# A change to a kernel

A Trainium2 kernel in raw Bass. Each change is traced through the code before it is run; then its result is given, and at the end why.

## The inputs

From the reference program:

~~~python
D_MODEL = 1024
BATCH = 1
SEQ = 256
DEPTH = 2
N_META = 16
BLOCK = 128
META_PAD = BLOCK - N_META
RMS_EPS = 1e-6
NEG_INF = -1e30
LRU_WIDTH = D_MODEL // 2
LRU_HEADS = 8
LRU_BLOCK_W = LRU_WIDTH // LRU_HEADS
CONV_W = 4
LRU_C = 8.0
ATT_HEADS = 8
ATT_KV_HEADS = 2
ATT_HEAD_DIM = 64
WINDOW = 128
ROPE_THETA = 500000.0
ROT_DIM = ATT_HEAD_DIM // 4
Q_WIDTH = ATT_HEADS * ATT_HEAD_DIM
KV_WIDTH = ATT_KV_HEADS * ATT_HEAD_DIM
AB_IN_WIDTH = 2 * LRU_WIDTH + Q_WIDTH + 2 * KV_WIDTH
AB_OUT_WIDTH = LRU_WIDTH + Q_WIDTH
SPLIT_AB = (LRU_WIDTH, 2 * LRU_WIDTH, 2 * LRU_WIDTH + Q_WIDTH, 2 * LRU_WIDTH + Q_WIDTH + KV_WIDTH)
RET_HEADS = 4
RET_QK_DIM = D_MODEL // RET_HEADS
RET_V_DIM = 2 * D_MODEL // RET_HEADS
RET_THETA = 10000.0
RET_IN_WIDTH = 6 * D_MODEL
SPLIT_RET = (D_MODEL, 2 * D_MODEL, 4 * D_MODEL)
D_FF = -(-8 * D_MODEL // (3 * 256)) * 256
F32 = jnp.float32
HEAD_DIM = 64
ROT_DIM_2 = HEAD_DIM // 4
DIFF_HEADS = 4
DIFF_VDIM = 2 * HEAD_DIM
SB_HEADS = 8
def setup_inputs(seed=0):
    out = dict(first_inputs(seed))
    for name, value in second_inputs(seed + 1).items():
        if name != "x":
            out[name + "_2"] = value
    return out
def setup_inputs(seed=0):
    import zlib
    import numpy as np
    out = dict(_drawn_inputs(seed))
    spreads = {}
    factors = {'mix_norm_ab': 2.922,
     'lru_b_a': 27.203,
     'lru_b_i': 8.0,
     'q_norm': 8.0,
     'k_norm': 8.0,
     'attn_sinks': 200.0,
     'lam_q1_2': 2.756,
     'diff_norm_g_2': 65.484,
     'g_ffn1_pre_2': 17.481,
     'g_ffn1_post_2': 109.022,
     'g_mix_post_2': 60.013,
     'g_ffn2_pre_2': 18.774,
     'g_ffn2_post_2': 139.637,
     'mix_norm_ret': 26.409,
     'ffn_norm': 5.404,
     'w_moba_o_2': 3.43,
     'g_mix_pre_2': 3.689}
    for name, (base, spread) in spreads.items():
        noise = np.random.default_rng([zlib.crc32(name.encode()), seed]).standard_normal(out[name].shape)
        drawn = base * np.exp(spread * noise) if base else spread * noise
        out[name] = __import__('jax').numpy.asarray(drawn.astype(out[name].dtype))
    for name, factor in factors.items():
        out[name] = (out[name] * factor).astype(out[name].dtype)
    return out
~~~

## The kernel

This version passes the check below. Parts that the changes do not touch are left out, as marked.

~~~python
import math
from contextlib import ExitStack
import numpy as np
import concourse.bass as bass
from concourse import mybir
F32 = mybir.dt.float32
F32R = mybir.dt.float32r
ALU = mybir.AluOpType
ACT = mybir.ActivationFunctionType
AX = mybir.AxisListType
P = 128
D = 1024
KT = D // P
META = 16
SEQ = 256
T1 = SEQ + META
T2 = SEQ
FF = 2816
NFF = FF // P
# ... lines 20 to 22 left out
SLOTS = 4
AHEAD = 2
CH = 2048
# ... lines 26 to 29 left out
TOK = [(0, META), (META, META + P), (META + P, T1)]
C_ID, C_TRI, C_ONE, C_PERM, C_NEGC, C_NEGT = (i * P for i in range(6))
# ... lines 32 to 35 left out
C_W = C_RC + 64
# ... lines 37 to 40 left out
G_MIX0, G_FFN, G_RET, G_CW, G_CB, G_BA, G_BI, G_LAM, G_QN, G_KN = 0, 8, 24, 32, 48, 52, 56, 60, 64, 65
NA = 66
G2 = NA
G_DG = G2 + 96
NB = 98
def tables():
# ... lines 47 to 49 left out
    row, col = a[:, None], a[None, :]
# ... lines 51 to 60 left out
    half = ROT // 2
# ... lines 62 to 107 left out
def build_program(nc, a):
    es = ExitStack()
    with es:
# ... lines 111 to 119 left out
        w_lo = place("w_lo", [P, SLOTS, CH], F32R, raw_at)
        w_hi, _ = new("w_hi", [P, SLOTS, CH], F32R)
        hT, _ = new("hT", [P, KT, T1])
        xn_hi, xn_at = new("xn_hi", [P, KT * T1], F32R)
        xn_lo, _ = new("xn_lo", [P, KT * T1], F32R)
        act_hi, a_at = new("act_hi", [P, NFF * T1], F32R)
        act_lo, _ = new("act_lo", [P, NFF * T1], F32R)
        _, y_at = new("Y", [P, 48 * T1])
        cst, _ = new("cst", [P, C_W])
        gcol, _ = new("gcol", [P, NA + NB])
        sacc, _ = new("sacc", [P, T1])
        std, _ = new("std", [P, T1])
        rstd, _ = new("rstd", [P, T1])
        hsq, _ = new("hsq", [P, 2, T1])
        misc, _ = new("misc", [P, 16])
        tokc, _ = new("tokc", [P, 16])
        rs1, _ = new("rs1", [P, 2, T1])
        mask_r, _ = new("mask_r", [P, 4, P], F32R)
# ... lines 138 to 150 left out
        x_nat, va, vb = layer_map(y_at, [("x_nat", [P, 3, D]), ("va", [P, P]), ("vb", [P, P])], y_end)
        out_sb, = layer_map(y_at, [("out_sb", [P, 2, D])], y_end)
        y0, e0, pt0, pts0, lru_w, c0, xsq, lamv, lamc = layer_map(y_at, [("y0", [P, 10, T1]), ("e0", [P, 8, 432]), ("pt0", [P, 4, 384]),
                                                           ("pts0", [P, T1]), ("lru_w", [P, 8, P]), ("c0", [P, M_W]), ("xsq", [P, D]), ("lamv", [P, 4, 2 * 64]), ("lamc", [P, 8])], y_end)
        xp, xc, la, li, lt, n0sq, vn0, rt0, rsw, kf, sm0, lam0, hr0, f0, hx0, dg, x3, sk8 = layer_map(
# ... lines 156 to 159 left out
        ssx, sdx, rx, r2x = (x3[:, n, :] for n in range(4))
        la2 = xp[:, :, 0:T1]
# ... lines 162 to 171 left out
        mo_hi, mo_lo = ([place(f"mo_{part}{x}", [P, 4 * T2], F32R, (qn_at, vn2_at, e2_at)[x] + q * 16 * T2) for x in range(3)]
                        for q, part in enumerate(("hi", "lo")))
        rsT = [rstd[:, 0:T1], rstd[:, 0:T2]]
# ... lines 175 to 177 left out
        ps = es.enter_context(nc.psum_tensor("banks", [P, 8 * 512], F32))
        def bank(b, n=1):
            return ps[:, b * 512:(b + n) * 512].rearrange("p (b c) -> p b c", c=512)
        ident, tri, ones = cst[:, C_ID:C_ID + P], cst[:, C_TRI:C_TRI + P], cst[:, C_ONE:C_ONE + P]
        perm, negc, negt = cst[:, C_PERM:C_PERM + P], cst[:, C_NEGC:C_NEGC + P], cst[:, C_NEGT:C_NEGT + P]
        ident_r, negc_r, negt_r, band_r = (mask_r[:, n, :] for n in range(4))
        sgn = cst[:, C_SGN:C_SGN + 384]
        eps_c, zero_c, one_c, qg8 = misc[:, 0:1], misc[:, 1:2], misc[:, 2:3], misc[:, 3:4]
        nlam = [misc[:, 4 + l:5 + l] for l in range(2)]
        sinks = misc[:, 8:16]
# ... lines 188 to 197 stand in the diff
            sem(name)
        raw_in = [S[f"raw{j}"] for j in range(4)]
        def chain(e, name):
            count = counts.setdefault(name, [0])
            def link(ins):
                count[0] += 1
                ins.then_inc(S[name], 1)
                e.wait_ge(S[name], count[0])
            return link
# ... lines 207 to 217 left out
        def load(e, n0, i, src, shape):
            if n0 >= SLOTS:
                e.wait_ge(S["pe_chunk"], n0 - SLOTS + 1 + 4 * i)
            kt, c = shape
            dst = raw[:, n0 % SLOTS, 0:kt * c].rearrange("p (k c) -> p k c", c=c)
            e.dma_start(dst, src).then_inc(raw_in[n0 % SLOTS], 16)
        def split_hi(n0, i):
            if n0 >= CHUNKS:
                return
            nc.scalar.wait_ge(raw_in[n0 % SLOTS], 16 * (n0 // SLOTS + 1) + 16 * i)
            if isinstance(i, int) and n0 in BOTH:
                nc.scalar.wait_ge(S[f"raw_up{BOTH.index(n0) % 2}"], 16 * (BOTH.index(n0) // 2 + 1))
            nc.scalar.activation(w_hi[:, n0 % SLOTS, :], raw[:, n0 % SLOTS, :], ACT.Copy).then_inc(S["w_hi"], 1)
        def split_lo(n0, i):
            if n0 >= CHUNKS:
                return
            nc.vector.wait_ge(S["w_hi"], n0 + 1 + 4 * i)
            nc.vector.tensor_tensor(w_lo[:, n0 % SLOTS, :], raw[:, n0 % SLOTS, :], w_hi[:, n0 % SLOTS, :].bitcast(F32),
                                    ALU.subtract).then_inc(S["w_lo"], 1)
# ... lines 237 to 242 left out
        def pe_narrow(e, n0, i, k0, t, first=None, halves=(0, 1)):
            e.wait_ge(S["w_lo"], n0 + 1 + 4 * i)
# ... lines 245 to 252 left out
            if 1 in halves:
                last.then_inc(S["pe_chunk"], 1)
        def pe_wide(e, n0, k, chunks, xh, xl, t, xt0=0, i=0, ready=None, free=None, order=range(8)):
            e.wait_ge(S["w_lo"], n0 + 1 + 4 * i)
            for m in order:
# ... lines 258 to 270 left out
                if k == chunks - 1 and m != 7:
                    last.then_inc(S["pe_tile"], 1)
            last.then_inc(S["pe_chunk"], 1)
        def wait_tile(e, w, m):
            name = WIDE[w]
            if m < 7:
                e.wait_ge(S["pe_tile"], 7 * w + m + 1)
            else:
                e.wait_ge(S["pe_chunk"], BASE[name] + dict(PLAN)[name])
        pe, act, dve, pool, sp = nc.tensor, nc.scalar, nc.vector, nc.gpsimd, nc.sync
# ... lines 281 to 288 left out
        def pool_sumsq(s, pi, t):
            for kt in range(KT):
                pool.wait_ge(S["hsq"], 8 * (pi - 1) + kt + 1)
                if kt == 0:
                    if s:
                        pool.wait_ge(S["stat"], s)
                    pool.tensor_copy(sacc[:, 0:t], hsq[:, 0, 0:t]).then_inc(S["hacc"], 1)
                else:
                    pool.wait_ge(S["hacc"], 8 * (pi - 1) + kt)
                    pool.tensor_tensor(sacc[:, 0:t], sacc[:, 0:t], hsq[:, kt % 2, 0:t], ALU.add).then_inc(S["hacc"], 1)
        def pe_stat(name, value, t):
            pe.wait_ge(S[name], value)
            pe.matmul(ps[:, 7 * 512:7 * 512 + t], ones, sacc[:, 0:t], start=True, stop=True).then_inc(S["stat"], 1)
        def act_std(s, t):
            act.wait_ge(S["stat"], s + 1)
            act.activation(std[:, 0:t], ps[:, 7 * 512:7 * 512 + t], ACT.Sqrt, bias=eps_c, scale=1.0 / D).then_inc(S["std"], 1)
        def dve_rstd(s, t):
            dve.wait_ge(S["std"], s + 1)
            dve.reciprocal(rstd[:, 0:t], std[:, 0:t]).then_inc(S["rstd"], 1)
            dve.wait_ge(S["rstd"], s + 1)
        def act_fill(pi, g0, base, off, t):
            for kt in range(KT):
                act.wait_ge(S["h_ready"], 8 * pi + kt + 1)
                if kt == 6:
                    act.wait_ge(S["pe_chunk"], base)
                act.activation(xn_hi[:, kt * t:(kt + 1) * t], hv(kt, off, t), ACT.Copy,
                               scale=gcol[:, g0 + kt:g0 + kt + 1]).then_inc(S["xh"], 1)
                if pi > 1 or kt >= 2:
                    act.wait_ge(S["hacc"], 8 * (pi - 1) + kt - 1)
                act.activation(hsq[:, kt % 2, 0:t], hv(kt, off, t), ACT.Square).then_inc(S["hsq"], 1)
        def dve_fill(f, kt, g0, off, t):
            dve.wait_ge(S["xh"], 8 * f + kt + 1)
            c = slice(kt * t, (kt + 1) * t)
            dve.scalar_tensor_tensor(out=xn_lo[:, c], in0=hv(kt, off, t), scalar=gcol[:, g0 + kt:g0 + kt + 1],
                                     in1=xn_hi[:, c].bitcast(F32), op0=ALU.mult, op1=ALU.subtract).then_inc(S["xl"], 1)
        def dve_residual(w, fill=None):
            for m in range(KT):
                wait_tile(dve, w, m)
                dve.tensor_tensor(hT[:, m, :], hT[:, m, :], ps[:, m * 512:m * 512 + T1], ALU.add).then_inc(S["h_ready"], 1)
# ... lines 328 to 344 left out
        def fill_wait(f, kt, tb):
            if f == 2:
                pe.wait_ge(S["xl"], 8 * 4 + kt + 1)
            else:
                pe.wait_ge(S["x2l"], 16 * (3 * ((f - 2) // 2) + 2 * (f % 2) - 1) + 8 * tb + kt + 1)
# ... lines 350 to 356 left out
        def pe_turn(j, tb, b):
            for half, done in enumerate(("yva", "yvd")):
# ... lines 359 to 363 left out
                ins.then_inc(S["yT"], 1)
        def pe_xffn(f, j):
            fi, base, dn = f - 2, BASE[f"gu{f}"], BASE[f"dn{f}"]
            def quarter(n0, u, q, tb, fill):
                b, slot = ring(f, u) + tb, n0 % SLOTS
                pe.wait_ge(S["w_lo"], n0 + 1)
# ... lines 370 to 419 left out
            a0, _, a1, _ = down_banks(f)
# ... lines 421 to 554 left out
        def dve_post(j, banks, turned, gy, g0, ahead=None):
            def leave(tb):
                a = banks[tb] * 512
                dve.wait_ge(S["ymm"] if tb == 0 else S["pe_chunk"], j + 1 if tb == 0 else POST_END[j])
                dve.wait_ge(S["yst"], 2 * j + tb + 1)
                dve.reciprocal(yrstd[:, tb:tb + 1], ystd[:, tb:tb + 1]).then_inc(S["yrs"], 1)
                dve.wait_ge(S["yrs"], 2 * j + tb + 1)
                dve.tensor_scalar(ysb[:, tb, 512:1024], ps[:, a:a + 512], yrstd[:, tb:tb + 1], None, ALU.mult).then_inc(S["yvd"], 1)
            def add(kt, tb):
                dve.wait_ge(S["yT"], 4 * j + 2 * tb + kt // 4 + 1)
                b = turned[2 * tb + kt // 4] * 512 + (kt % 4) * P
                dve.scalar_tensor_tensor(out=hcol(kt, tb), in0=ps[:, b:b + P], scalar=gcol[:, gy + kt:gy + kt + 1], in1=hcol(kt, tb),
                                         op0=ALU.mult, op1=ALU.add).then_inc(S["h2"], 1)
            def fill_lo(kt, tb):
                if g0 is None:
                    return
                dve.wait_ge(S["x2h"], 16 * j + 8 * tb + kt + 1)
                dve.scalar_tensor_tensor(out=tok(xn_lo, kt, tb), in0=hcol(kt, tb), scalar=gcol[:, g0 + kt:g0 + kt + 1],
                                         in1=tok(xn_hi, kt, tb).bitcast(F32), op0=ALU.mult, op1=ALU.subtract).then_inc(S["x2l"], 1)
# ... lines 574 to 588 left out
        def pool_fill(j, s):
            pool.wait_ge(S["x2l"], 16 * j + 16)
            pool.wait_ge(S["sq2"], 4 * j + 4)
            pool.tensor_tensor(sq4[:, :, 0:512], sq4[:, :, 0:512], sq4[:, :, 512:1024], ALU.add).then_inc(S["sa2"], 1)
            pool.wait_ge(S["sa2"], 3 * j + 1)
            pool.tensor_tensor(sq4[:, :, 0:256], sq4[:, :, 0:256], sq4[:, :, 256:512], ALU.add).then_inc(S["sa2"], 1)
            pool.wait_ge(S["sa2"], 3 * j + 2)
            pool.wait_ge(S["stat"], s)
            pool.tensor_tensor(sacc[:, 0:T2].rearrange("p (n t) -> p n t", t=P), sq4[:, :, 0:128], sq4[:, :, 128:256],
                               ALU.add).then_inc(S["sa2"], 1)
        def sp_xffn(f, w_gate, w_up, w_dn):
# ... lines 600 to 606 left out
            for q in range(2):
                n0 = base + 20 + q
                sp.wait_ge(S["pe_chunk"], n0 - SLOTS + 1)
                both = raw[:, n0 % SLOTS, :].rearrange("p (k c) -> p k c", c=512)
                sp.dma_start(both[:, :, 0:256], gv[:, 4 * q:4 * q + 4, 2560:2816]).then_inc(raw_in[n0 % SLOTS], 16)
                sp.dma_start(both[:, :, 256:512], uv[:, 4 * q:4 * q + 4, 2560:2816]).then_inc(S[f"raw_up{q}"], 16)
# ... lines 613 to 632 left out
        def dve_ffn(f, s, t):
            rs = rstd[:, 0:t]
            def gu(n0, i, k0):
# ... lines 636 to 641 left out
                if k0 % 2 == 0:
                    if c >= 2:
                        dve.wait_ge(S["al"], NPAIR * f + c - 1 + 2 * i)
                    dve.wait_ge(S["pe_chunk"], n0 + 1 + 4 * i)
                    dve.tensor_tensor(g, bank(0, 2)[:, :, 0:t], rep(rs, 2, t), ALU.mult).then_inc(S["g1"], 1)
                else:
                    dve.wait_ge(S["pe_chunk"], n0 + 1 + 4 * i)
# ... lines 649 to 671 left out
        def pool_ffn(f, t):
            rs = rep(rstd[:, 0:t], 2, t)
            def pair(c, i):
# ... lines 675 to 685 left out
                pool.tensor_tensor(lo, g, hi.bitcast(F32), ALU.subtract).then_inc(S["al"], 1)
# ... lines 687 to 707 left out
        va_rows = [(G_MIX0, a["mix_norm_ab"], 8), (G_FFN, a["ffn_norm"], 16), (G_RET, a["mix_norm_ret"], 8),
                   (G_CW, a["lru_conv_w"][0], 16), (G_CB, a["lru_conv_b"], 4), (G_BA, a["lru_b_a"].rearrange("a h w -> a (h w)"), 4),
                   (G_BI, a["lru_b_i"].rearrange("a h w -> a (h w)"), 4), (G_LAM, a["lru_lambda"], 4)]
        vb_rows = [(16 * n, a[g], 16) for n, g in enumerate(
# ... lines 712 to 717 left out
        def sp_in0(k):
            n0 = BASE["in0"] + k
            if n0 >= SLOTS:
                sp.wait_ge(S["pe_chunk"], n0 - SLOTS + 1)
            dst = raw[:, n0 % SLOTS, :].rearrange("p (k c) -> p k c", c=256)
            if k in (3, 5):
                v = a["ab_w_in"][0].rearrange("(k p) c -> p k c", p=P)
                for n in range(4):
                    m, kv = n // 2, n % 2
                    c = 1024 + 256 * kv + 64 * (k - 3) + 64 * m
                    sp.dma_start(dst[:, :, 64 * n:64 * n + 64], v[:, :, c:c + 64]).then_inc(S["raw_q" if k == 3 else "raw_r"] if n else raw_in[n0 % SLOTS], 16)
            elif k == 0:
                sp.dma_start(dst[:, 0:4, :], in0_cols(k)[:, 0:4, :]).then_inc(raw_in[n0 % SLOTS], 16)
                sp.dma_start(dst[:, 4:8, :], in0_cols(k)[:, 4:8, :]).then_inc(S["raw_h"], 16)
            else:
# ... lines 733 to 741 stand in the diff
            for row, src, rows in vb_rows:
                sp.dma_start(vb[row:row + rows, :], src.rearrange("l (k p) -> (l k) p", p=P)).then_inc(S["in_vb"], 16)
            for k in range(2, 7):
                sp_in0(k)
# ... lines 746 to 756 stand in the diff
                act.wait_ge(landed, 16)
                c = slice(1024 * half, 1024 * half + 1024)
# ... lines 759 to 777 stand in the diff
            pool.dma_start(c0[:, :], tab_m).then_inc(S["in_lru"], 16)
            pool.wait_ge(S["memz"], 2)
            for n, name in enumerate(("lru_w_a", "lru_w_i")):
                for half in range(2):
# ... lines 782 to 788 stand in the diff
            pool.wait_ge(S["in_lru"], 16 * 10)
# ... lines 790 to 806 stand in the diff
            link(dve.memset(misc[:, 0:1], EPS))
            link(dve.memset(misc[:, 2:3], 1.0))
            link(dve.memset(hr0[:, :, :], 1.0))
            link(dve.memset(sm0[:, :, :, :], 0.0))
            dve.memset(ssx, 1.0).then_inc(S["memd"], 1)
            def token_tile(kt):
                dve.wait_ge(S["xT"], kt + 1)
                dve.tensor_copy(hT[:, kt, :], ps[:, kt * 512:kt * 512 + T1]).then_inc(S["h_ready"], 1)
            def first_lo(half, name, done):
# ... lines 816 to 833 stand in the diff
            for n, (lo, hi) in enumerate(TOK):
                ins = dve.tensor_scalar(dg[0:hi - lo, n, 0:hi - lo], ident[0:hi - lo, 0:hi - lo], rx[0:hi - lo, n:n + 1], None, ALU.mult)
            ins.then_inc(S["dgr"], 1)
            dve.wait_ge(S["vecT"], 2)
            dve.tensor_copy(gcol[:, NA:NA + NB], ps[:, 7 * 512:7 * 512 + NB]).then_inc(S["gains"], 1)
            dve.wait_ge(S["gains"], 2)
            for n in (1, 5):
                c = gcol[:, G2 + 16 * n:G2 + 16 * n + 16]
                link(dve.tensor_scalar(c, c, 0.5, None, ALU.mult))
            for l in range(2):
                c = gcol[:, G_DG + l:G_DG + l + 1]
                link(dve.tensor_scalar(c, c, 1.0 - LAM_INIT[l], None, ALU.mult))
        Q0T, KRT, VT = 4, 8, 9
        TCOLS = ((0, 16, META), (16, 160, P), (160, 432, P))
        GROUP_BANKS = ((4, 5, 6, 7), (0, 1, 2, 3))
        def sp_in(name, w, peel, loops, tail):
            v = w.rearrange("(k p) c -> p k c", p=P)
            def narrow(n0, i, k0):
                src = v[:, :, k0 * 256:k0 * 256 + 256] if isinstance(i, int) else v[:, :, bass.ds(k0 * 256 + i * 1024, 256)]
                load(sp, n0, i, src, (KT, 256))
            sweep(sp, BASE[name], 0, peel, loops, tail, narrow)
        def sp_out0():
# ... lines 856 to 859 left out
            for k in range(2, 4):
                n0 = base + k
                sp.wait_ge(S["pe_chunk"], n0 - SLOTS + 1)
                for kv, landed in enumerate((raw_in[n0 % SLOTS], S[f"raw_up{k - 2}"])):
                    r = 512 + 256 * kv + 128 * (k - 2)
                    dst = raw[64 * kv:64 * kv + 64, n0 % SLOTS, :].rearrange("p (j c) -> p j c", c=D)
                    sp.dma_start(dst, w[r:r + 128, :].rearrange("(j d) c -> d j c", d=64)).then_inc(landed, 16)
# ... lines 867 to 873 left out
        def pe_l0():
            base = BASE["in0"]
            def half(k, m):
                n0, slot = base + k, (base + k) % SLOTS
                pe.wait_ge(S["w_lo"], n0 + 1)
                out = ps[:, (2 * (k % 2) + m) * 512:(2 * (k % 2) + m) * 512 + T1]
                for kt in range(KT):
                    w = slice(kt * 256 + m * P, kt * 256 + (m + 1) * P)
                    wh, wl = w_hi[:, slot, w], w_lo[:, slot, w]
                    xh, xl = xn_hi[:, kt * T1:(kt + 1) * T1], xn_lo[:, kt * T1:(kt + 1) * T1]
                    pe.matmul(out, wh, xh, start=(kt == 0), stop=False)
                    pe.matmul(out, wh, xl, start=False, stop=False)
                    last = pe.matmul(out, wl, xh, start=False, stop=(kt == KT - 1))
                if m:
                    last.then_inc(S["pe_chunk"], 1)
# ... lines 889 to 893 left out
            def squares(j0, j1, at, first):
# ... lines 895 to 901 left out
                ins.then_inc(S["sqm0"], 1)
            def gates(kt):
                pe.wait_ge(S["xcd"], kt + 1)
                if kt >= 2:
                    pe.wait_ge(S["lru_r"], kt - 1)
                b = (4 + 2 * (kt % 2)) * 512
                mm(ps[:, b:b + T1], lru_w[:, kt, :], xc[:, kt, :], True, True)
                mm(ps[:, b + 512:b + 512 + T1], lru_w[:, 4 + kt, :], xc[:, kt, :], True, True).then_inc(S["gate_mm"], 1)
            def scores(g):
# ... lines 911 to 928 left out
                ins.then_inc(S["sc0"], 1)
            def turn_p(g):
# ... lines 931 to 936 left out
                for s in range(4):
                    e, r = e0[:, 4 * g + s, :], slice(32 * s, 32 * s + 32)
                    mm(ps[r, bs[0] + 384:bs[0] + 512], e[:, 16:48], ident, True)
                    mm(ps[r, bs[1] + 384:bs[1] + 512], e[:, 160:192], ident, True)
                    ins = mm(ps[r, bs[2] + 384:bs[2] + 400], e[0:META, 0:32], ident[0:META, 0:META], True, True)
                ins.then_inc(S["tr0"], 1)
            def attend(g):
                pe.wait_ge(S["ptd"], g + 1)
                pe.wait_ge(S["pta"], g + 1)
                pe.wait_ge(S["vn0"], 1)
                for pair in range(2):
                    b = GROUP_BANKS[g][pair] * 512
                    for step in range(3):
                        for kv in range(2):
                            s = 2 * pair + kv
                            out, vc = ps[64 * kv:64 * kv + 64, b:b + T1], slice(64 * kv, 64 * kv + 64)
                            r = slice(32 * s, 32 * s + META)
                            if step == 0:
                                mm(out, vn0[r, 0, vc], pts0[r, :], True)
                            elif step == 1:
                                mm(out[:, META:T1], vn0[:, 1, vc], pt0[:, s, 0:256])
                            else:
                                ins = mm(out[:, META + P:T1], vn0[:, 2, vc], pt0[:, s, 256:384], False, True)
                ins.then_inc(S["pv0"], 1)
# ... lines 961 to 974 stand in the diff
            for n in (1, 2, 0):
                lo, hi = TOK[n]
                ins = mm(ps[:, 7 * 512 + lo:7 * 512 + hi], ones[0:hi - lo, :], dg[0:hi - lo, n, 0:hi - lo], n == 1, n == 0)
            ins.then_inc(S["rbc"], 1)
            half(1, 1)
            pe.wait_ge(S["ed"], 1)
            half(2, 0)
            half(2, 1)
            pe.wait_ge(S["in_lru"], 16 * 10)
            gates(0)
            pe.wait_ge(S["rcp0"], 1)
            gates(1)
            pe.wait_ge(S["ed"], 2)
            half(3, 0)
            gates(2)
            gates(3)
            half(3, 1)
            pe.wait_ge(S["lru_r"], 4)
            pe.wait_ge(S["ea"], 1)
            pe.wait_ge(S["ed"], 3)
            swap((KRT,), 4).then_inc(S["perm0"], 1)
            squares(4, 5, 6 * 512, True)
            for s in range(4):
# ... lines 998 to 1004 stand in the diff
            pe.wait_ge(S["kd0"], 1)
            swap((Q0T, Q0T + 1), 4).then_inc(S["perm0"], 1)
            pe.wait_ge(S["hrs"], 1)
            squares(0, 2, 6 * 512, True)
            half(4, 1)
            pe.wait_ge(S["kd0"], 2)
# ... lines 1011 to 1020 stand in the diff
            half(5, 1)
            pe.wait_ge(S["ed"], 4)
            half(6, 0)
            pe.wait_ge(S["ed"], 6)
            swap((Q0T + 2, Q0T + 3), 2).then_inc(S["perm0"], 1)
            pe.wait_ge(S["ea"], 3)
# ... lines 1027 to 1033 stand in the diff
            out0 = BASE["out0"]
            def out(k, ms):
                n0, slot = out0 + k, (out0 + k) % SLOTS
                pe.wait_ge(S["w_lo"], n0 + 1)
                if k < 2:
                    pe.wait_ge(S["yrnn"], 1)
                else:
                    pe.wait_ge(S["xcat_l"], k - 1)
                for m in ms:
# ... lines 1043 to 1045 left out
                    for j in range(2):
                        c, w = (2 * k + j) * T1, slice(j * D + m * P, j * D + (m + 1) * P)
                        xh, xl = xn_hi[:, c:c + T1], xn_lo[:, c:c + T1]
                        pe.matmul(o, w_hi[:, slot, w], xh, start=(k == 0 and j == 0), stop=False)
                        pe.matmul(o, w_hi[:, slot, w], xl, start=False, stop=False)
                        last = pe.matmul(o, w_lo[:, slot, w], xh, start=False, stop=(k == 3 and j == 1))
                    if k == 3 and m < 7:
                        last.then_inc(S["pe_tile"], 1)
# ... lines 1054 to 1060 left out
            out(0, (2, 3, 0, 1)).then_inc(S["pe_chunk"], 1)
            out(1, (2, 3, 0, 1)).then_inc(S["pe_chunk"], 1)
            for m in range(4):
                last = out(2, (m,))
                if m == 3:
                    last.then_inc(S["pe_chunk"], 1)
                out(3, (m,))
            out(3, (4, 5, 6, 7)).then_inc(S["pe_chunk"], 1)
        def dve_l0():
            link = chain(dve, "chain_dve")
            base, out0 = BASE["in0"], BASE["out0"]
            rs2, rs1t = rep(rsT[0], 2, T1), rstd[:, 0:T1]
            def conv(kt):
                w = lambda j: gcol[:, G_CW + 4 * j + kt:G_CW + 4 * j + kt + 1]
                x = xc[:, kt, :]
                link(dve.tensor_scalar(x, xp[:, kt, 0:T1], w(0), gcol[:, G_CB + kt:G_CB + kt + 1], ALU.mult, ALU.add))
                for j in range(1, 4):
                    ins = dve.scalar_tensor_tensor(out=x, in0=xp[:, kt, j:j + T1], scalar=w(j), in1=x, op0=ALU.mult, op1=ALU.add)
                    if j < 3:
                        link(ins)
                    else:
                        ins.then_inc(S["xcd"], 1)
            def chunk_out(k, dst):
                dve.wait_ge(S["pe_chunk"], base + k + 1)
                dve.tensor_tensor(dst, bank(2 * (k % 2), 2)[:, :, 0:T1], rs2, ALU.mult).then_inc(S["ed"], 1)
            def factors(q, c0_, c1_):
                dve.wait_ge(S["hrs"], q)
                x = f0[:, :, c0_:c1_]
                link(dve.reciprocal(x, hr0[:, :, c0_:c1_]))
                return link(dve.tensor_tensor(x, x, rx.unsqueeze(2).to_broadcast([P, 3, c1_ - c0_]), ALU.mult))
# ... lines 1091 to 1103 stand in the diff
                for n, (lo, hi, m) in enumerate(TCOLS):
                    ins = dve.tensor_reduce(slots4(sm0[0:m, 0, n, :], g), v[0:m, :, :, lo:hi], AX.X, ALU.max)
                link(ins)
                h = slice(4 * g, 4 * g + 4)
                sk = sk8[:, h].unsqueeze(1).to_broadcast([P, 3, 4])
                link(dve.tensor_tensor(sm0[:, 0, :, h], sm0[:, 0, :, h], f0[:, :, h], ALU.mult))
                link(dve.tensor_tensor(sm0[:, 0, :, h], sm0[:, 0, :, h], sk, ALU.max))
                link(dve.tensor_scalar(sm0[:, 1, :, h], sm0[:, 0, :, h], -1.0, None, ALU.mult))
                dve.tensor_tensor(sm0[:, 3, :, h], sm0[:, 1, :, h], sk, ALU.add).then_inc(S["mx0"], 1)
            def normalise(g):
                dve.wait_ge(S["ex0"], g + 1)
                h = slice(4 * g, 4 * g + 4)
                link(dve.tensor_tensor(sm0[:, 2, :, h], sm0[:, 2, :, h], sm0[:, 3, :, h], ALU.add))
                link(dve.reciprocal(sm0[:, 4, :, h], sm0[:, 2, :, h]))
                for n, (lo, hi, m) in enumerate(TCOLS):
                    e = e0[0:m, h, lo:hi]
                    dve.tensor_tensor(e, e, sm0[0:m, 4, n, h].unsqueeze(2).to_broadcast([m, 4, hi - lo]), ALU.mult).then_inc(S["pr0"], 1)
            def turned(g):
                dve.wait_ge(S["pta"], g + 1)
                dve.tensor_copy(pt0[:, :, :], bank(GROUP_BANKS[g][0], 4)[:, :, 0:384]).then_inc(S["ptd"], 1)
            def heads_lo(g):
                dve.wait_ge(S["xcat_h"], 1 + g)
                at0, b = (4 + 2 * g) * T1, GROUP_BANKS[g][0]
                dve.tensor_tensor(tiles(xn_lo[:, at0:at0 + 2 * T1], T1), bank(b, 2)[:, :, 0:T1],
                                  tiles(xn_hi[:, at0:at0 + 2 * T1], T1).bitcast(F32), ALU.subtract).then_inc(S["xcat_l"], 1)
            split_lo(base + 2, 0)
            dve.wait_ge(S["memz"], 1)
            dve.wait_ge(S["rcp0"], 1)
            chunk_out(0, xp[:, 0:2, 3:3 + T1])
            dve.wait_ge(S["ed"], 1)
            conv(0)
            conv(1)
            dve.wait_ge(S["lru_i"], 1)
            link(dve.tensor_scalar(lam0[:, 2, :], lam0[:, 1, :], 2.0, None, ALU.add))
            dve.reciprocal(lam0[:, 2, :], lam0[:, 2, :]).then_inc(S["lru_s"], 1)
            chunk_out(1, xp[:, 2:4, 3:3 + T1])
            split_lo(base + 3, 0)
            dve.wait_ge(S["ed"], 2)
            conv(2)
            conv(3)
            dve.wait_ge(S["pe_chunk"], base + 3)
            dve.tensor_tensor(y0[:, VT, :], ps[:, 512:512 + T1], rs1t, ALU.mult).then_inc(S["ed"], 1)
            split_lo(base + 4, 0)
            dve.wait_ge(S["in_lru"], 16 * 10)
            link(dve.tensor_copy(sk8.rearrange("p (t k) -> p t k", k=2), sinks.rearrange("p (k t) -> p t k", t=4)))
            for l in range(2):
                for n in range(2):
                    q, k = lamv[:, 2 * n, 64 * l:64 * l + 64], lamv[:, 2 * n + 1, 64 * l:64 * l + 64]
                    dve.tensor_tensor_reduce(q, q, k, 1.0, 0.0, ALU.mult, ALU.add,
                                             lamc[:, 2 * l + n:2 * l + n + 1]).then_inc(S["lamd"], 1)
            dve.wait_ge(S["perm0"], 1)
            link(dve.tensor_tensor(rsw[:, 0, :], ps[:, 2048:2048 + T1], cst[:, C_SIN:C_SIN + T1], ALU.mult))
            dve.wait_ge(S["rc0"], 1)
            dve.tensor_tensor(kf[:, :], rt0[:, 4, :], rsw[:, 0, :], ALU.add).then_inc(S["kd0"], 1)
            factors(1, 8, 10)
# ... lines 1159 to 1178 stand in the diff
            split_lo(out0, 0)
            for kt in range(4):
                ins = dve.tensor_tensor_scan(xc[:, kt, :], la[:, kt, :], lt[:, kt, :], 0.0, ALU.mult, ALU.add)
            link(ins)
            normalise(0)
            chunk_out(6, y0[:, 2:4, :])
            rope_q(1)
            factors(3, 4, 8)
            dve.wait_ge(S["gelu"], 1)
            dve.tensor_tensor(lt[:, :, :], xc[:, :, :], y0[:, 0:4, :], ALU.mult).then_inc(S["scan"], 1)
            turned(0)
            dve.wait_ge(S["yrnh"], 1)
            dve.tensor_tensor(tiles(xn_lo[:, 0:4 * T1], T1), lt[:, :, :], tiles(xn_hi[:, 0:4 * T1], T1).bitcast(F32),
                              ALU.subtract).then_inc(S["yrnn"], 1)
# ... lines 1193 to 1207 left out
        def act_l0():
# ... lines 1209 to 1211 left out
            def heads_std(q, j0, j1, at):
                act.wait_ge(S["sqm0"], q)
# ... lines 1214 to 1218 left out
                ins.then_inc(S["hrs"], 1)
# ... lines 1220 to 1229 left out
            def turned_meta(g):
# ... lines 1231 to 1234 left out
                act.activation(pts0[:, 0:META], ps[:, c:c + META], ACT.Copy).then_inc(S["pta"], 1)
            def heads_hi(g):
                act.wait_ge(S["pv0"], g + 1)
                at0, b = (4 + 2 * g) * T1, GROUP_BANKS[g][0]
                act.activation(tiles(xn_hi[:, at0:at0 + 2 * T1], T1), bank(b, 2)[:, :, 0:T1], ACT.Copy).then_inc(S["xcat_h"], 1)
            split_hi(base + 2, 0)
            act.wait_ge(S["rbc"], 1)
            act.activation(rstd[:, 0:T1], ps[:, 7 * 512:7 * 512 + T1], ACT.Copy).then_inc(S["rcp0"], 1)
            link(act.activation(ee, gcol[:, G_LAM:G_LAM + 4], ACT.Abs))
            act.activation(ee, ee, ACT.Exp, scale=-1.0).then_inc(S["lru_i"], 1)
            act.wait_ge(S["raw_q"], 48)
            split_hi(base + 3, 0)
            split_hi(base + 4, 0)
            act.wait_ge(S["pe_chunk"], base + 3)
            act.activation(y0[:, KRT, :], ps[:, 0:T1], ACT.Copy, scale=gcol[:, G_KN:G_KN + 1])
            act.activation(n0sq[:, 4, :], ps[:, 0:T1], ACT.Square).then_inc(S["ea"], 1)
            for kt in range(4):
                act.wait_ge(S["gate_mm"], kt + 1)
                b = (4 + 2 * (kt % 2)) * 512
                act.activation(la[:, kt, :], ps[:, b:b + T1], ACT.Sigmoid, bias=gcol[:, G_BA + kt:G_BA + kt + 1])
                act.activation(li[:, kt, :], ps[:, b + 512:b + 512 + T1], ACT.Sigmoid,
                               bias=gcol[:, G_BI + kt:G_BI + kt + 1]).then_inc(S["lru_r"], 1)
            act.wait_ge(S["lru_a"], 1)
            act.wait_ge(S["lru_r"], 4)
            for kt in range(4):
                act.activation(lt[:, kt, :], la[:, kt, :], ACT.Tanh, scale=lam0[:, 0, kt:kt + 1])
            act.wait_ge(S["pe_chunk"], base + 4)
# ... lines 1262 to 1268 stand in the diff
            heads_std(2, 0, 2, 6 * 512)
            split_hi(base + 6, 0)
            act.wait_ge(S["lamd"], 4)
            act.activation(lamc[:, 4:8], lamc[:, 0:4], ACT.Exp).then_inc(S["lamd"], 1)
# ... lines 1273 to 1281 stand in the diff
            split_hi(out0 + 1, 0)
            act.wait_ge(S["ed"], 7)
            act.activation(y0[:, 0:4, :], y0[:, 0:4, :], ACT.Gelu_apprx_tanh).then_inc(S["gelu"], 1)
            turned_meta(0)
            act.wait_ge(S["scan"], 1)
            act.activation(tiles(xn_hi[:, 0:4 * T1], T1), lt[:, :, :], ACT.Copy).then_inc(S["yrnh"], 1)
            split_hi(out0 + 2, 0)
            heads_hi(0)
# ... lines 1290 to 1296 left out
        def pool_l0():
            link = chain(pool, "chain_pool")
            lam, ee, s_, s2, p_ = (lam0[:, n, :] for n in range(5))
            pool.wait_ge(S["lru_s"], 1)
            link(pool.tensor_tensor(s_, ee, s_, ALU.mult))
            link(pool.tensor_tensor(s2, s_, s_, ALU.mult))
            link(pool.tensor_scalar(p_, s2, 1.0 / 17, 1.0 / 15, ALU.mult, ALU.add))
# ... lines 1304 to 1310 left out
            pool.tensor_scalar(lam, lam, -8.0, None, ALU.mult).then_inc(S["lru_a"], 1)
            pool.wait_ge(S["in_cst"], 16)
            for n, (src, t0, t1, i0) in enumerate((("ea", KRT, KRT + 1, 4), ("ea", Q0T, Q0T + 2, 0), ("ed", Q0T + 2, Q0T + 4, 2))):
                if n == 2:
                    pool.wait_ge(S["ed"], 5)
                    pool.tensor_tensor(n0sq[:, 2:4, :], rsw[:, :, :], rsw[:, :, :], ALU.mult).then_inc(S["ea"], 1)
                pool.wait_ge(S[src], (1, 2, 6)[n])
                pool.tensor_tensor(rt0[:, i0:i0 + t1 - t0, :], y0[:, t0:t1, :], rep(cst[:, C_COS:C_COS + T1], t1 - t0, T1),
                                   ALU.mult).then_inc(S["rc0"], 1)
                if n == 1:
                    pool.wait_ge(S["lru_r"], 4)
                    pool.wait_ge(S["xcd"], 4)
                    pool.tensor_tensor(li[:, :, :], li[:, :, :], xc[:, :, :], ALU.mult).then_inc(S["lru_b"], 1)
# ... lines 1324 to 1388 left out
        def dve_l1():
            link = chain(dve, "chain_dve")
            base = BASE["in1"]
            def leave_chunk(n0, i, k0):
                dve.wait_ge(S["pe_chunk"], n0 + 1 + 4 * i)
# ... lines 1394 to 1407 left out
            def decay(h):
# ... lines 1409 to 1412 left out
                dve.tensor_tensor(pz1[0:META, h % 2, :], ps[0:META, 2560:2560 + T1],
                                  rtab[0:META, R_D0 + T1 * h:R_D0 + T1 * (h + 1)], ALU.mult).then_inc(S["rpt"], 1)
# ... lines 1415 to 1441 left out
        def rope1(e, v, ta, tb, link, done):
            x1, x2 = (v.rearrange("p (h two) t -> p two h t", two=2)[:, n] for n in range(2))
            cos, sin = rep(rtab[:, R_COS:R_COS + T1], 4, T1), rep(rtab[:, R_SIN:R_SIN + T1], 4, T1)
            def first():
                e.wait_ge(S["in_ret"], 16)
                e.wait_ge(S["evac"], EVB["in1"] + 8)
                link(e.tensor_tensor(ta, x1, cos, ALU.mult))
            return [first,
# ... lines 1450 to 1453 left out
                    lambda: e.tensor_tensor(x2, x2, tb, ALU.add).then_inc(S[done], 1)]
# ... lines 1455 to 2013 left out
        def _(e):
# ... lines 2015 to 2030 left out
        def _(e):
# ... lines 2032 to 2048 left out
        def _(e):
# ... lines 2050 to 2066 left out
        def _(e):
# ... lines 2068 to 2086 left out
        def _(e):
# ... lines 2088 to 2115 left out
~~~

## The check

Each version is built for the chip and then run in the instruction-level simulator with its race detector on. The run must end, and the outputs must be finite and agree with the reference within bounds. A version can fail by a data race, a semaphore race, a deadlock, NaN or inf, wrong values, a read of memory that it has not written, or a refusal by the build. The simulator fills memory that was never written with NaN and refuses most reads of bytes that still belong to an earlier tile.

## Change 1, to the kernel above

~~~diff
--- before.py
+++ after.py
@@ -188,10 +188,10 @@
         S = {}
         def sem(name):
             S[name] = es.enter_context(nc.semaphore(name))
-        for name in """in_x in_va in_vb memd xsd dgr rbc rcp0 ed ea hrs kd0 ropeq0 ptd pta yrnh raw_q raw_r raw_h w_h0 w_l0 lru_s in_cst in_lru in_ret out_dram raw0 raw1 raw2 raw3 w_hi w_lo pe_chunk pe_tile h_ready stat std rstd
+        for name in """in_x in_x2 in_va in_vb memd xsd dgr rbc rcp0 ed ea hrs kd0 ptd pta yrnh raw_q raw_r raw_h w_h0 w_l0 lru_s in_cst in_lru in_ret out_dram raw0 raw1 raw2 raw3 w_hi w_lo pe_chunk pe_tile h_ready stat std rstd
             xh xl g1 silu silur act ah al evac hsq hacc
-            raw_up0 raw_up1 gmm gsil gact gT fh fl ymm ysq yst yrs yva yvd yT h2 x2h x2l sq2 sa2 vecT gains xT memz masks hb0 xcd gate_mm
-            lru_r lru_i lru_a lru_t lru_m lru_b scan gelu yrnn sqm0 perm0 rc0 vt0 vn0 sc0
+            raw_up0 raw_up1 gmm gsil gact gT fh fl ymm ysq yst yrs yva yvd yT h2 x2h x2l sq2 sa2 vecT gains xT memz masks xcd gate_mm
+            lru_r lru_i lru_a lru_m lru_b scan gelu yrnn sqm0 perm0 rc0 vn0 sc0
             mx0 ex0 pr0 tr0 pv0 xcat_h xcat_l retsil ropeq ropek vtr vnc rsc rpt rpv rcp rsq rsm rstdr ron rog rog_hi
             fcopy_act sc2 mxh mxl sig qs8 mgm qev qrp qtr qcp vev gev wmm mg mga mpc mtr mx2 ex2 pr2 tr2 ptc2 pv2 ov2 sb1 sb2 sbe sbw dsq dsm
             dstd dnorm m_hi m_lo chain_dve chain_pool chain_act lamd fint fcopy""".split():
@@ -733,9 +733,12 @@
                 sp.dma_start(dst, in0_cols(k)).then_inc(raw_in[n0 % SLOTS], 16)
         def sp_start():
             sp.dma_start(cst[:, 0:P], tab_c[:, 0:P]).then_inc(S["in_x"], 16)
-            sp.dma_start(x_nat[0:META, 0, :], a["meta_tokens"]).then_inc(S["in_x"], 16)
             sp.dma_start(x_nat[:, 1, :], a["x"][0][0:P, :]).then_inc(S["in_x"], 16)
-            sp.dma_start(x_nat[:, 2, :], a["x"][0][P:2 * P, :]).then_inc(S["in_x"], 16)
+            sp.dma_start(x_nat[:, 2, :], a["x"][0][P:2 * P, :]).then_inc(S["in_x2"], 16)
+            sp.dma_start(x_nat[0:META, 0, :], a["meta_tokens"]).then_inc(S["in_x2"], 16)
+            for row, name in ((G_QN, "q_norm"), (G_KN, "k_norm")):
+                for half in range(2):
+                    sp.dma_start(va[row:row + 1, half * 64:half * 64 + 64], a[name]).then_inc(S["in_va"], 16)
             sp_in0(0)
             sp_in0(1)
             sp.dma_start(cst[:, P:C_W], tab_c[:, P:C_W]).then_inc(S["in_cst"], 16)
@@ -746,11 +749,8 @@
         def act_start():
             for row, src, rows in va_rows:
                 act.dma_start(va[row:row + rows, :], src.rearrange("l (k p) -> (l k) p", p=P)).then_inc(S["in_va"], 16)
-            for row, name in ((G_QN, "q_norm"), (G_KN, "k_norm")):
-                for half in range(2):
-                    act.dma_start(va[row:row + 1, half * 64:half * 64 + 64], a[name]).then_inc(S["in_va"], 16)
             def fill_hi(kt):
-                act.wait_ge(S["h_ready"], kt + 1)
+                act.wait_ge(S["xT"], kt + 1)
                 act.activation(xn_hi[:, kt * T1:(kt + 1) * T1], ps[:, kt * 512:kt * 512 + T1], ACT.Copy,
                                scale=gcol[:, G_MIX0 + kt:G_MIX0 + kt + 1]).then_inc(S["xh"], 1)
             def first_hi(half, landed, done):
@@ -759,19 +759,24 @@
                 act.activation(w_hi[:, 0, c], raw[:, 0, c], ACT.Copy).then_inc(S[done], 1)
             link = chain(act, "chain_act")
             act.wait_ge(S["memd"], 2)
-            act.wait_ge(S["in_x"], 64)
-            for n, (lo, hi) in enumerate(TOK):
-                link(act.activation(xsq[0:hi - lo, :], x_nat[0:hi - lo, n, :], ACT.Square, accum_out=ssx[0:hi - lo, n:n + 1]))
-            first_hi(0, raw_in[0], "w_h0")
+            act.activation(sdx, ssx, ACT.Sqrt)
             act.wait_ge(S["gains"], 1)
             for kt in range(KT):
                 fill_hi(kt)
+                if kt == 2:
+                    first_hi(0, raw_in[0], "w_h0")
             first_hi(1, S["raw_h"], "w_hi")
             split_hi(1, 0)
+            act.wait_ge(S["in_x"], 32)
+            act.wait_ge(S["in_x2"], 32)
+            for n, (lo, hi) in enumerate(TOK):
+                link(act.activation(xsq[0:hi - lo, :], x_nat[0:hi - lo, n, :], ACT.Square, accum_out=ssx[0:hi - lo, n:n + 1]))
             act.activation(sdx, ssx, ACT.Sqrt, bias=eps_c, scale=1.0 / D).then_inc(S["xsd"], 1)
         def pool_start():
             pool.memset(xp[:, :, 0:3], 0.0).then_inc(S["memz"], 1)
             pool.memset(lru_w[:, :, :], 0.0).then_inc(S["memz"], 1)
+            pool.wait_ge(S["in_x"], 32)
+            pool.wait_ge(S["in_x2"], 32)
             for n, name in enumerate(("lam_q1_2", "lam_k1_2", "lam_q2_2", "lam_k2_2")):
                 pool.dma_start(lamv[:, n, :], a[name].rearrange("l d -> (l d)").partition_broadcast(P)).then_inc(S["in_lru"], 16)
             pool.dma_start(sinks, a["attn_sinks"].rearrange("l d -> (l d)").partition_broadcast(P)).then_inc(S["in_lru"], 16)
@@ -782,7 +787,6 @@
                     src = a[name][0].rearrange("(k two) i j -> two i k j", two=2)[half]
                     pool.dma_start(lru_w[half * 64:half * 64 + 64, 4 * n:4 * n + 4, half * 64:half * 64 + 64],
                                   src).then_inc(S["in_lru"], 16)
-            pool.wait_ge(S["in_x"], 64)
             pool.wait_ge(S["in_cst"], 16)
             for n, c in enumerate((C_ID, C_NEGC, C_NEGT)):
                 pool.tensor_copy(mask_r[:, n, :], cst[:, c:c + P]).then_inc(S["masks"], 1)
@@ -790,17 +794,23 @@
             pool.tensor_copy(band_r, c0[:, M_BAND:M_BAND + P]).then_inc(S["masks"], 1)
         def pe_start():
             pe.wait_ge(S["memd"], 1)
-            for _ in range(8):
+            for _ in range(4):
                 pe.matmul(ps[:, 7 * 512:7 * 512 + 256], hsq[:, 0, 0:P], hsq[:, 0, 0:256], start=True, stop=True)
-            pe.wait_ge(S["in_x"], 64)
+            def turn_tile(kt, n):
+                lo, hi = TOK[n]
+                b = kt * 512
+                return pe.transpose(ps[:, b + lo:b + hi], x_nat[0:hi - lo, n, kt * P:(kt + 1) * P], ident[0:hi - lo, 0:hi - lo])
+            pe.wait_ge(S["in_x"], 32)
             for kt in range(KT):
-                b = kt * 512
-                for n, (lo, hi) in enumerate(TOK):
-                    m = hi - lo
-                    ins = pe.transpose(ps[:, b + lo:b + hi], x_nat[0:m, n, kt * P:(kt + 1) * P], ident[0:m, 0:m])
-                ins.then_inc(S["xT"], 1)
+                turn_tile(kt, 1)
             pe.wait_ge(S["in_va"], 16 * (len(va_rows) + 4))
             pe.transpose(ps[:, 7 * 512 + 288:7 * 512 + 288 + NA], va[0:NA, :], ident[0:NA, 0:NA]).then_inc(S["vecT"], 1)
+            pe.wait_ge(S["in_x2"], 32)
+            for kt in range(KT):
+                if kt == KT - 1:
+                    pe.wait_ge(S["gains"], 1)
+                turn_tile(kt, 2)
+                turn_tile(kt, 0).then_inc(S["xT"], 1)
         def dve_start():
             link = chain(dve, "chain_dve")
             dve.memset(hsq[:, :, :], 0.0).then_inc(S["memd"], 1)
@@ -816,18 +826,29 @@
                 dve.wait_ge(S[name], 1)
                 c = slice(1024 * half, 1024 * half + 1024)
                 dve.tensor_tensor(w_lo[:, 0, c], raw[:, 0, c], w_hi[:, 0, c].bitcast(F32), ALU.subtract).then_inc(S[done], 1)
-            for kt in range(KT - 1):
-                token_tile(kt)
+            def first_fill(kt):
+                dve.wait_ge(S["xh"], kt + 1)
+                c = slice(kt * T1, (kt + 1) * T1)
+                dve.scalar_tensor_tensor(out=xn_lo[:, c], in0=ps[:, kt * 512:kt * 512 + T1], scalar=gcol[:, G_MIX0 + kt:G_MIX0 + kt + 1],
+                                         in1=xn_hi[:, c].bitcast(F32), op0=ALU.mult, op1=ALU.subtract).then_inc(S["xl"], 1)
             dve.wait_ge(S["vecT"], 1)
             dve.tensor_copy(gcol[:, 0:NA], ps[:, 7 * 512 + 288:7 * 512 + 288 + NA]).then_inc(S["gains"], 1)
-            token_tile(KT - 1)
             dve.wait_ge(S["gains"], 1)
             link(dve.tensor_scalar(qg8, gcol[:, G_QN:G_QN + 1], 0.125, None, ALU.mult))
+            for kt in range(2):
+                first_fill(kt)
+                token_tile(kt)
             first_lo(0, "w_h0", "w_l0")
-            for kt in range(KT):
-                dve_fill(0, kt, G_MIX0, 0, T1)
+            for kt in range(2, 5):
+                first_fill(kt)
             first_lo(1, "w_hi", "w_lo")
+            for kt in range(5, KT):
+                first_fill(kt)
+            for kt in (2, 3):
+                token_tile(kt)
             split_lo(1, 0)
+            for kt in range(4, KT):
+                token_tile(kt)
             dve.wait_ge(S["xsd"], 1)
             link(dve.reciprocal(rx, sdx))
             link(dve.scalar_tensor_tensor(out=r2x, in0=rx, scalar=1.0 / 64, in1=rx, op0=ALU.mult, op1=ALU.mult))
@@ -961,14 +982,18 @@
             for kt in range(KT):
                 if kt in (0, 4):
                     pe.wait_ge(S["w_lo" if kt else "w_l0"], 1)
-                pe.wait_ge(S["xl"], max(kt + 1, 2))
+                pe.wait_ge(S["xl"], kt + 1)
+                if kt == 0:
+                    pe.wait_ge(S["h_ready"], 2)
                 for m in range(2):
                     last = product(pe, m, 0, kt * 256 + m * P, xn_hi[:, kt * T1:(kt + 1) * T1], xn_lo[:, kt * T1:(kt + 1) * T1],
                                    T1, kt == 0, kt == KT - 1)
             last.then_inc(S["pe_chunk"], 1)
+            pe.wait_ge(S["h_ready"], 4)
+            half(1, 0)
+            pe.wait_ge(S["h_ready"], KT)
             pe.wait_ge(S["in_vb"], 16 * len(vb_rows))
             pe.transpose(ps[:, 7 * 512:7 * 512 + NB], vb[0:NB, :], ident[0:NB, 0:NB]).then_inc(S["vecT"], 1)
-            half(1, 0)
             pe.wait_ge(S["dgr"], 1)
             pe.wait_ge(S["gains"], 2)
             pe.wait_ge(S["in_cst"], 16)
@@ -998,7 +1023,7 @@
                 mm(ps[32 * s:32 * s + 32, 5 * 512:5 * 512 + P], y0[:, VT, 0:32], ident, True)
             for n in (1, 2):
                 ins = pe.transpose(ps[:, 5 * 512 + n * P:5 * 512 + (n + 1) * P], y0[:, VT, TOK[n][0]:TOK[n][1]], ident)
-            ins.then_inc(S["vt0"], 1)
+            ins.then_inc(S["perm0"], 1)
             half(4, 0)
             pe.wait_ge(S["ea"], 2)
             pe.wait_ge(S["vn0"], 1)
@@ -1011,10 +1036,9 @@
             for n in (1, 2, 0):
                 lo, hi = TOK[n]
                 ins = mm(ps[:, 7 * 512 + lo:7 * 512 + hi], hx0[0:hi - lo, n, :], ident[0:hi - lo, 0:hi - lo], n == 1, n == 0)
-            ins.then_inc(S["hb0"], 1)
+            ins.then_inc(S["rbc"], 1)
             half(5, 0)
-            pe.wait_ge(S["ropeq0"], 1)
-            pe.wait_ge(S["kd0"], 3)
+            pe.wait_ge(S["kd0"], 4)
             pe.wait_ge(S["hrs"], 2)
             pe.wait_ge(S["masks"], 4)
             scores(0)
@@ -1027,7 +1051,7 @@
             squares(2, 4, 3 * 512 + 288, False)
             half(6, 1)
             turn_p(0)
-            pe.wait_ge(S["ropeq0"], 2)
+            pe.wait_ge(S["kd0"], 5)
             pe.wait_ge(S["ed"], 7)
             scores(1)
             attend(0)
@@ -1091,13 +1115,13 @@
             def rope_q(g):
                 b = (4, 2)[g] * 512
                 q = y0[:, Q0T + 2 * g:Q0T + 2 * g + 2, :]
-                dve.wait_ge(S["perm0"], 2 + g)
+                dve.wait_ge(S["perm0"], 3 + g)
                 if g:
                     dve.wait_ge(S["hrs"], 3)
                 link(dve.tensor_tensor(rsw[:, :, :], ps[:, b:b + 1024].rearrange("p (n c) -> p n c", c=512)[:, :, 0:T1],
                                        rep(cst[:, C_SIN:C_SIN + T1], 2, T1), ALU.mult))
                 dve.wait_ge(S["rc0"], 2 + g)
-                dve.tensor_tensor(q, rt0[:, 2 * g:2 * g + 2, :], rsw[:, :, :], ALU.add).then_inc(S["ropeq0"], 1)
+                dve.tensor_tensor(q, rt0[:, 2 * g:2 * g + 2, :], rsw[:, :, :], ALU.add).then_inc(S["kd0"], 1)
             def maxima(g):
                 dve.wait_ge(S["sc0"], g + 1)
                 v = group_view(g)
@@ -1159,20 +1183,20 @@
             dve.tensor_copy(hx0.rearrange("p n (k d) -> p n k d", d=64), f0[:, :, 8:10].unsqueeze(3).to_broadcast([P, 3, 2, 64])).then_inc(S["kd0"], 1)
             rope_q(0)
             split_lo(base + 5, 0)
-            dve.wait_ge(S["hb0"], 1)
+            dve.wait_ge(S["rbc"], 2)
             dve.wait_ge(S["kd0"], 1)
             dve.tensor_tensor(kf[:, :], kf[:, :], ps[:, 7 * 512:7 * 512 + T1], ALU.mult).then_inc(S["kd0"], 1)
             chunk_out(4, y0[:, 0:2, :])
             factors(2, 0, 4)
             split_lo(base + 6, 0)
-            dve.wait_ge(S["lru_t"], 1)
+            dve.wait_ge(S["lru_m"], 1)
             dve.scalar_tensor_tensor(out=lt[:, :, :], in0=la2, scalar=1.0, in1=lt[:, :, :], op0=ALU.add, op1=ALU.mult).then_inc(S["lru_m"], 1)
             maxima(0)
             dve.wait_ge(S["pe_chunk"], base + 6)
             dve.tensor_copy(rsw[:, :, :], bank(2, 2)[:, :, 0:T1]).then_inc(S["ed"], 1)
             dve.wait_ge(S["ed"], 5)
             dve.tensor_scalar(y0[:, Q0T + 2:Q0T + 4, :], rsw[:, :, :], qg8, None, ALU.mult).then_inc(S["ed"], 1)
-            dve.wait_ge(S["lru_m"], 2)
+            dve.wait_ge(S["lru_m"], 3)
             link(dve.memset(lt[:, :, 0:1], 1.0))
             dve.wait_ge(S["lru_b"], 1)
             link(dve.tensor_tensor(lt[:, :, :], lt[:, :, :], li[:, :, :], ALU.mult))
@@ -1262,7 +1286,7 @@
             act.activation(y0[:, Q0T:Q0T + 2, :], bank(2, 2)[:, :, 0:T1], ACT.Copy, scale=qg8)
             act.activation(n0sq[:, 0:2, :], bank(2, 2)[:, :, 0:T1], ACT.Square).then_inc(S["ea"], 1)
             heads_std(1, 4, 5, 6 * 512)
-            act.wait_ge(S["vt0"], 1)
+            act.wait_ge(S["perm0"], 2)
             act.activation(vn0[:, :, :], ps[:, 5 * 512:5 * 512 + 3 * P].rearrange("p (n c) -> p n c", c=P), ACT.Copy).then_inc(S["vn0"], 1)
             act.wait_ge(S["raw_r"], 48)
             split_hi(base + 5, 0)
@@ -1273,9 +1297,9 @@
             for kt in range(4):
                 ins = act.activation(la[:, kt, :], la[:, kt, :], ACT.Exp, scale=lam0[:, 0, kt:kt + 1])
             link(ins)
-            act.activation(la2, la[:, :, :], ACT.Square).then_inc(S["lru_t"], 1)
+            act.activation(la2, la[:, :, :], ACT.Square).then_inc(S["lru_m"], 1)
             split_hi(out0, 0)
-            act.wait_ge(S["lru_m"], 1)
+            act.wait_ge(S["lru_m"], 2)
             act.activation(lt[:, :, :], lt[:, :, :], ACT.Sqrt, scale=-1.0).then_inc(S["lru_m"], 1)
             exponentials(0)
             heads_std(3, 2, 4, 3 * 512 + 288)
~~~

### Trace

1. Inventory, in diff order.
- Names: `in_x2` is new. `ropeq0`, `hb0`, `vt0` and `lru_t` are gone.
- SP start: x tile 2 and the meta rows now count on `in_x2`, and the q/k norm rows of `va` move here from ACT.
- ACT start: `fill_hi` waits `xT`, a dummy Sqrt is added, and the squares move after `split_hi(1, 0)`.
- Pool start: the in_x/in_x2 waits stand before the DMAs.
- PE start: 4 warmups; transposes are ordered by token tile, with `gains` before tiles 2 and 0 of bank 7.
- DVE start: `first_fill` reads PSUM and is interleaved with `token_tile`.
- PE layer 0: new `h_ready` waits of 2, 4 and 8, with `half(1, 0)` moved forward.
- Merged: `vt0` into `perm0`, `hb0` into `rbc`, `ropeq0` into `kd0`, `lru_t` into `lru_m`.

2. Input counts. `in_x` gets ident and x tile 1, 2 × 16 = 32. `in_x2` gets tile 2 and meta, also 32. Every printed wait asks for the full 32 of each. `in_va` gets `len(va_rows)` DMAs from ACT and 4 from SP, and PE waits for 16*(len+4), the whole total. The Trainium skill's DMA page warns that only a full count proves landing when DMAs share a semaphore, and these waits are all full counts. The four moved DMAs write `va[64]` and `va[65]` in two 64-column halves, inside NA = 66.

3. Can the first transposes read data that has not landed? `turn_tile(kt, 1)` reads x_nat tile 1 and ident, both under `in_x` 32. `turn_tile(kt, 2)` and `(kt, 0)` stand after `in_x2` 32. Columns are 16:144, 144:272 and 0:16 of bank kt, so all 272 columns are written before the `xT` increment on the tile-0 transpose. PE matmuls finish in order, so `xT` covers all three. No transpose accumulates, so cleared bits lose no data.

4. Bank 7 holds vecT at columns 288:354. DVE copies it after `vecT` 1. Meanwhile PE writes banks 0 to 6 only, and at kt = 7 it waits `gains` 1, which is the increment of that copy. Bank 7 is therefore never read and written together.

5. ACT and DVE on one bank: the PSUM page says even read against read collides. ACT reads bank kt after `xT` kt+1. DVE's `first_fill(kt)` waits `xh` kt+1, the completion of that ACT read. Is any `token_tile(kt)` ahead of its `first_fill`? The DVE order is f0 t0 f1 t1, low half 0, f2 f3 f4, low half 1, f5 f6 f7, t2 t3, split 1, t4 to t7. Each t comes after its own f, so the two readers are separated in every bank. ACT's wait on `gains` also keeps it off bank 7 during the gain copy.

6. `first_fill` has one PSUM tensor, one SBUF tensor and an SBUF pointer scalar, which is legal. `gcol` was waited through `gains`. `xl` reaches 8 as before, and `h_ready` reaches 8 with tiles in order 0 to 7.

7. PE overwriting banks. The first product writes the pair that chunk 0 is read from, banks 0 and 1. `h_ready` 2 follows f0, t0, f1, t1, so both are free. `half(1, 0)` writes bank 2·1+0 = 2 after `h_ready` 4, when t2 and t3 are done. `half(1, 1)` uses bank 3 later. The second vecT transpose writes bank 7 columns 0:98 after `h_ready` 8, past f7 and t7. Gates use banks 4 to 7 later still.

8. Is there a cycle at the start? ACT needs `gains`, DVE needs `vecT`, and PE needs the input DMAs, `memd` 1 and, at kt = 7, `gains` 1, which DVE raises after `vecT`. ACT then fills 0, 1, 2, `first_hi(0)` (raw0 at 16), 3 to 7, `first_hi(1)` and `split_hi(1)`, none of which waits on DVE beyond `gains`. DVE's `first_lo(0)` needs `w_h0`, and `first_lo(1)` needs `w_hi` 1, both supplied. PE at kt = 0 needs `w_l0`; at kt = 4 it needs `w_lo` 1 and `xl` 5, both reached before any DVE wait on PE's product. `half(1, 0)` needs `w_lo` 2, produced by `split_lo(1, 0)` from `w_hi` 2. DVE then waits `xsd`, which ACT supplies, sends `dgr` and waits `vecT` 2. PE issues that transpose before its `dgr` wait, so the chain closes.

9. The dummy Sqrt reads `ssx`, set to 1.0 under `memd` 2, and its `sdx` result is overwritten by the real Sqrt behind linked squares on the same FIFO queue. The values are finite. x_nat overlaps y0 and the head of e0, so does the later square pass meet a new tenant? The ACT write of `y0[:, KRT]` follows the linked squares, each of which ACT waits for. DVE's first y0 write follows its `xsd` wait. Pool writes only `xp`, `lru_w`, `mask_r` and DMA targets at that stage; c0 and lru_w lie from word 7984 on, against x_nat's 3072. This closes on the layout.

10. Ident for DVE's `dg`: `xsd` comes after ACT's `in_x` 32. Pool's mask copies have their own `in_x` wait earlier in the queue.

11. `perm0`, all PE: K swap 1, V turn 2, first q swap 3, second q swap 4. Waits are DVE 1, ACT 2 for vn0, and `rope_q` 3+g = 3, 4. They match. `rbc`, all PE: 1 for the rstd broadcast, 2 for hx0. ACT waits 1 and DVE 2.

12. `kd0`, all DVE: kf sum 1, hx0 2, `rope_q(0)` 3, kf product 4, `rope_q(1)` 5. PE waits 1, 2, 4 before `scores(0)` and 5 before `scores(1)`. Old `kd0` 3 plus `ropeq0` 1 is exactly 4.

13. `lru_m` has two writers. ACT's Square gives 1, DVE waits 1 and gives 2, ACT waits 2 and its Sqrt gives 3, and DVE waits 3. Could another increment meet a wait? Each increment depends on the previous one through a wait, so no value has two sources.

14. Left-out lines might use a removed name or an old count, but nothing printed shows it. The riskiest new access is the DVE PSUM read in `first_fill` beside ACT's; `dve.wait_ge(S["xh"], kt + 1)` closes it, and `h_ready` 2/4/8 guards the overwrites. The forecast is a pass.

Verdict before the run: it passes the check (chance of passing: 86 in 100).

### Result

The version failed with a data race.

~~~text
RaceCondition: Single-core race (core 0)
WRITE(x3_102) without proper synchronization with prior op READ(x3_102) which is Activation instruction #9, but this WRITE is only synchronized with Activation instructions through #0.
Prior Instruction I-11656 : ACT Activation wait:S[memd]>=2 out=[dt.float32@x3_102_set+3:[[12, 128], [1, 3]]] in=[dt.float32@x3_102_set:[[12, 128], [1, 3]], 0, 1, 0] func=ActivationFunctionType.Sqrt 
Current Instruction I-11682 : ACT Activation wait:S[in_x2]>=32 out=[dt.float32@xsq_83_set:[[1024, 16], [1, 1024]], dt.float32@x3_102_set:[[12, 16], [1, 1]]] in=[dt.float32@x_nat_73_set:[[3072, 16], [1, 1024]], 0, 1, 0] func=ActivationFunctionType.Square  update:S[chain_act]++1
~~~

## Trying a fix

Step 9 names the dummy Sqrt but counts only its `sdx` result. The message names its input. I-11656, Activation #9, waits `memd` >= 2, reads the three `ssx` columns of `x3` and carries no semaphore update. I-11682 is the first Square of the moved loop, with 16 partitions for the meta rows: its `accum_out` writes `ssx[0:16, 0:1]` after a wait on `in_x2` and is ordered only through Activation #0. The `fill_hi` calls and splits between them share the queue, but nothing printed there waits for #9. The change's bare `act.activation(sdx, ssx, ACT.Sqrt)` sets it off. One repair is to make ACT wait for the dummy's completion before the squares. `link` increments `chain_act` on the instruction and waits for it, which also orders the dummy's write of `sdx` before the real Sqrt's. A wait elsewhere would need its own increment.

~~~diff
--- before.py
+++ after.py
@@ -760,5 +760,5 @@
             link = chain(act, "chain_act")
             act.wait_ge(S["memd"], 2)
-            act.activation(sdx, ssx, ACT.Sqrt)
+            link(act.activation(sdx, ssx, ACT.Sqrt))
             act.wait_ge(S["gains"], 1)
             for kt in range(KT):
~~~

The dummy now raises `chain_act` to 1 and ACT waits for 1, so both its read of `ssx` and its write of `sdx` are complete before the squares. Later links count from the shared list in `counts`, so their waits move up by one with their increments. The wait depends on no other engine beyond `memd`, so it adds no cycle. The remaining risks are a left-out literal count on `chain_act` and a second race in the reordered start. Chance of passing: 86 in 100.

The patched version passed the check.

The run confirms that a completion wait after the dummy Sqrt cures the race; the patched version was not run on a chip. The patch gives up the dummy's freedom to be in flight while ACT goes on to its `gains` wait and the fills. "A wait elsewhere would need its own increment" is false: the later fills on ACT's queue raise `xh`, and a wait on that before the squares would cover the dummy too.

## Why change 1 failed

The rule comes from the message: on ACT a write after a read needs a wait that covers the completion of the reader, or of a later activation on its queue, or an explicit drain. Queue order alone does not count on ACT. Before the change there was no early Sqrt, and `memd` 2 covered DVE's memset of `ssx`.

For a chip, the skill pages call ACT's queue strict FIFO and measure stale same-engine read-after-write. This failure is a write-after-read, and the runs shown are of the simulator only.

The trace in hindsight. Step 9 failed. It said the `sdx` result "is overwritten by the real Sqrt behind linked squares on the same FIFO queue". That is true of the output, but the step did not ask who next writes the operand that the dummy reads. The printed `accum_out=ssx[...]` answers that. The links between the squares come too late: the first wait stands after the first square. The kernel's habit of `link(...)` between dependent same-engine instructions pointed to the rule.

The pair on `sdx` that step 9 closed was already ordered: ACT waits for each linked square before the real Sqrt, and those squares stand behind the dummy on the same queue. The kernel relies on the same cover where the Copy into `y0[:, KRT, :]` has no increment and the Square after it raises `ea`. The patched version orders both pairs with one wait.

The counts in steps 2 and 11 to 13 recount correctly. Step 14 ranked `first_fill` as riskiest, which was not where the failure lay.

To carry over. When a warm-up or table-loading activation without an increment is added, list every later access to both its input and its output, on the same engine too, and require for each conflicting one a semaphore path from that instruction, from a later activation on its queue or from an explicit drain behind it, or, on the same engine, an explicit drain between them.
